# A change to a kernel

A Trainium2 kernel in Tile. Each change is traced through the code before it is run; then its result is given, and at the end why.

## The inputs

From the reference program:

~~~python
D_MODEL = 1024
BATCH = 1
SEQ = 512
DEPTH = 2
N_A_LAYERS = DEPTH // 2
N_B_LAYERS = DEPTH - N_A_LAYERS
CONV_WIDTH = 31
HEAD_DIM = 64
N_HEADS = D_MODEL // HEAD_DIM
N_KV_HEADS = N_HEADS // 4
GROUP = N_HEADS // N_KV_HEADS
WINDOW = 128
BLOCK = 128
N_BUCKETS = 32
MAX_DISTANCE = 128
D_FF = -(-8 * D_MODEL // (3 * 256)) * 256
EPS = 1e-6
NEG_INF = -1e30
kernel_name = "yoco_conformer_swa_sink_hybrid"
_drawn_inputs = setup_inputs
def setup_inputs(seed: int = 0) -> dict:
    key = jax.random.key(seed)
    ks = jax.random.split(key, 24)
    f32 = jnp.float32
    D, HD, KVD = D_MODEL, N_HEADS * HEAD_DIM, N_KV_HEADS * HEAD_DIM
    nrm = lambda k, shape, scale: jax.random.normal(k, shape, f32) * scale
    gain = lambda k, shape: 1.0 + 0.05 * jax.random.normal(k, shape, f32)
    return {
        "x": jax.random.normal(ks[0], (BATCH, SEQ, D), f32),
        "norm_mix": gain(ks[1], (DEPTH, D)),
        "norm_ffn": gain(ks[2], (DEPTH, D)),
        "conv_w_pw1": nrm(ks[3], (N_A_LAYERS, D, 2 * D), D ** -0.5),
        "conv_b_pw1": nrm(ks[4], (N_A_LAYERS, 2 * D), 0.02),
        "conv_w_dw": nrm(ks[5], (N_A_LAYERS, CONV_WIDTH, D), CONV_WIDTH ** -0.5),
        "conv_b_dw": nrm(ks[6], (N_A_LAYERS, D), 0.02),
        "conv_ln_g": gain(ks[7], (N_A_LAYERS, D)),
        "conv_ln_b": nrm(ks[8], (N_A_LAYERS, D), 0.02),
        "conv_w_pw2": nrm(ks[9], (N_A_LAYERS, D, D), D ** -0.5),
        "conv_b_pw2": nrm(ks[10], (N_A_LAYERS, D), 0.02),
        "norm_kv": gain(ks[11], (D,)),
        "w_kv": nrm(ks[12], (D, 2 * KVD), D ** -0.5),
        "w_q": nrm(ks[13], (N_B_LAYERS, D, HD), D ** -0.5),
        "w_o": nrm(ks[14], (N_B_LAYERS, HD, D), HD ** -0.5),
        "sinks": nrm(ks[15], (N_B_LAYERS, N_HEADS), 0.5),
        "rel_bias": nrm(ks[16], (N_BUCKETS, N_HEADS), 0.5),
        "ffn_w_up": nrm(ks[17], (DEPTH, D, 2 * D_FF), D ** -0.5),
        "ffn_w_down": nrm(ks[18], (DEPTH, D_FF, D), D_FF ** -0.5),
        "norm_final": gain(ks[19], (D,)),
    }
def setup_inputs(seed=0):
    import zlib
    import numpy as np
    out = dict(_drawn_inputs(seed))
    spreads = {}
    factors = {'conv_b_pw1': 3.659, 'conv_ln_b': 4.162, 'norm_kv': 4.739, 'sinks': 8.0}
    for name, (base, spread) in spreads.items():
        noise = np.random.default_rng([zlib.crc32(name.encode()), seed]).standard_normal(out[name].shape)
        drawn = base * np.exp(spread * noise) if base else spread * noise
        out[name] = __import__('jax').numpy.asarray(drawn.astype(out[name].dtype))
    for name, factor in factors.items():
        out[name] = (out[name] * factor).astype(out[name].dtype)
    return out
~~~

## The kernel

This version passes the check below. Parts that the changes do not touch are left out, as marked.

~~~python
from contextlib import ExitStack, nullcontext
import numpy as np
import concourse.bass as bass
import concourse.tile as tile
from concourse import mybir
from concourse.masks import make_identity
from concourse._compat import with_exitstack
F32 = mybir.dt.float32
F32R = mybir.dt.float32r
AF = mybir.ActivationFunctionType
ALU = mybir.AluOpType
PSUM = bass.MemoryType.PSUM
DRAM = bass.MemoryType.DRAM
P = 128
D = 1024
S = 512
FF = 2816
KT = D // P
FT = FF // P
TAPS = 31
PAD = TAPS - 1
NH = 16
HD = 64
NBLK = S // P
BAND = 2 * P
NBUCKET = 32
EPS = 1e-6
# ... lines 28 to 37 stand in the diff
ROUND_COLS = [4 * sum(ROUNDS[:ct]) for ct in range(KT + 1)]
Q_HEADS = [g * 8 + s * 4 + j for g in range(2) for j in range(4) for s in range(2)]
HEAD_COLS = np.concatenate([np.arange(h * HD, (h + 1) * HD) for h in Q_HEADS])
PARAM_COLS = {}
_c = 0
for _n, _k in (("mix0", 8), ("mix1", 8), ("ffn0", 8), ("ffn1", 8), ("b1", 16), ("bdw", 8),
               ("lng", 8), ("lnb", 8), ("b2", 8), ("kv", 8), ("fin", 8)):
    PARAM_COLS[_n] = _c
    _c += _k
NPARAM = _c
def chunk_plan():
    plan = []
    def pw1():
        plan.extend(("pw1", ct, half) for ct in range(KT) for half in range(2))
    def pw2():
        for g in range(2):
            for kp in range(KT // 2):
                plan.append(("pw2", kp, g))
    def ups(layer, lo, hi):
        for pair in range(lo, hi):
            if pair >= PLAIN[layer]:
                plan.extend(("prod", layer, pair, j) for j in range(7))
                continue
            for half in range(2):
                for which in range(2):
# ... lines 63 to 70 stand in the diff
                plan.append(("down", layer, kp, g))
    pw1()
    pw2()
    for part in HALVES0:
        ffn(0, *part)
    for part in range(2):
        for half in range(2):
            plan.append(("kv", part, half))
    for quarter in range(4):
        for half in range(2):
            plan.append(("q", half, quarter))
    for part in range(2):
        for g in range(2):
            for kp in range(2):
                plan.append(("o", part * 2 + kp, g))
    for part in HALVES1:
        ffn(1, *part)
    ups(1, *LAST)
    for kp in range(*LAST):
        for g in range(2):
            plan.append(("down", 1, kp, g))
    return plan
PLAN = chunk_plan()
CHUNKS = [c for c in dict.fromkeys(PLAN) if "prod" not in c[0]]
CHUNKS += [("up", layer, pair, half, which) for layer in range(2) for pair in range(PLAIN[layer], FT // 2)
           for which in range(2) for half in range(2)]
CHUNKS += [("dn", layer, key, half, which) for _, layer, key, j in (c for c in PLAN if c[0] == "dprod") if j == 0
           for which in range(2) for half in range(2)]
CHUNK_AT = {c: i for i, c in enumerate(CHUNKS)}
def lay_weights(w):
    out = np.zeros((len(CHUNKS), P, 1024), np.float32)
    q = w["w_q"][0][:, HEAD_COLS]
    o = w["w_o"][0][HEAD_COLS, :]
    for i, c in enumerate(CHUNKS):
# ... lines 105 to 117 stand in the diff
        else:
            src = {"pw2": w["conv_w_pw2"][0], "o": o}.get(c[0])
            if src is None:
                src = w["ffn_w_down"][c[1]]
            kp, g = c[-2], c[-1]
            t = src[kp * 256:(kp + 1) * 256, g * 512:(g + 1) * 512].reshape(2, P, 512)
        out[i, :, 0:t.shape[0] * t.shape[2]] = t.transpose(1, 0, 2).reshape(P, -1)
    return out
def lay_rounds(w):
    taps = w["conv_w_dw"][0].reshape(TAPS, KT, 4, 32)
    t = np.empty((4, 32, ROUND_COLS[-1]), np.float32)
    for ct, r in enumerate(ROUNDS):
        j = TAPS - N_DIAG[ct] - 4 * r
        part = taps[j:j + 4 * r, ct].reshape(r, 4, 4, 32)
        t[:, :, ROUND_COLS[ct]:ROUND_COLS[ct + 1]] = part.transpose(1, 3, 2, 0).reshape(4, 32, 4 * r)
    return t.reshape(P, -1)
def lay_params(w):
    vecs = {
# ... lines 136 to 139 left out
        "b2": w["conv_b_pw2"][0], "kv": w["norm_kv"], "fin": w["norm_final"],
    }
    return np.concatenate([vecs[n].reshape(-1, P) for n in PARAM_COLS]).T.copy()
def band_onehot():
    dist = np.arange(128)
    half = NBUCKET // 2
# ... lines 146 to 155 left out
def hybrid_trunk(ctx: ExitStack, tc: tile.TileContext, xT, W, prm_in, wdw_in, rnd_in, sinks, relb, onehot, fin, out):
    nc = tc.nc
    cpool = ctx.enter_context(tc.tile_pool(name="const", bufs=1))
    quads = ctx.enter_context(tc.tile_pool(name="quads", bufs=11))
    wpool = ctx.enter_context(tc.tile_pool(name="wts", bufs=4))
    tmp = ctx.enter_context(tc.tile_pool(name="tmp", bufs=5))
    small = ctx.enter_context(tc.tile_pool(name="small", bufs=4))
    ps = ctx.enter_context(tc.tile_pool(name="ps", bufs=8, space=PSUM))
    dpool = ctx.enter_context(tc.tile_pool(name="dram", bufs=1, space=DRAM))
    ctr = [0]
    def uid(s):
        ctr[0] += 1
        return f"{s}{ctr[0]}"
    def bank():
        return ps.tile([P, 512], F32, tag="bank", name=uid("bank"))
    def quad(dt=F32R):
        return quads.tile([P, 4, 512], dt, tag="quad", name=uid("quad"))
    def temp():
        return tmp.tile([P, 512], F32, tag="tmp", name=uid("tmp"))
    def f32(ap):
        return ap.bitcast(F32)
    stream = {"dma": 0, "split": 0, "use": 0}
    raws, splits = {}, {}
    str_pool, hid_pool = [None], [None]
    SPLIT_AHEAD, dma_ahead = 3, [6]
    lo_engine = [nc.vector]
    split_limit, held = [2 * KT], [()]
    four = {}
    def width(i):
        return N_DOWN * 256 if PLAN[i][0] == "dprod" else 1024
    def load_block(i):
        kind, layer, key, j = PLAN[i]
        if j == 0:
            four[kind, layer, key] = str_pool[0].tile([P, 3, 1024], F32, tag="blocks", name=uid("blocks"))
        if j < 2:
            w = width(i)
# ... lines 192 to 198 stand in the diff
            if j:
                nc.sync.dma_start(f[:, 2, 0:w], part(1, 1))
    def block(i):
# ... lines 202 to 208 stand in the diff
            return a12
        if j == 2:
# ... lines 211 to 218 stand in the diff
        while stream["dma"] < min(len(PLAN), upto):
            i = stream["dma"]
            kind, j = PLAN[i][0], PLAN[i][-1]
            if "prod" in kind:
                if str_pool[0] is None or j == 0 and block_until[-2] >= stream["split"]:
                    return
# ... lines 225 to 231 stand in the diff
                stream["dma"] += 1
                continue
            if raw_until[-4] >= stream["split"]:
                return
            raw_until.append(i)
            r = wpool.tile([P, 1024], F32, tag="raw", name=uid("raw"), bufs=4)
            nc.sync.dma_start(r, W[CHUNK_AT[PLAN[i]]])
            raws[i] = r
            stream["dma"] += 1
    def advance():
        u = stream["use"]
        load(u + dma_ahead[0])
        while stream["split"] < min(len(PLAN), u + SPLIT_AHEAD, split_limit[0]):
            i = stream["split"]
            if i >= stream["dma"]:
                return
            split_chunk(i)
    def split_chunk(i):
        r = block(i) if "prod" in PLAN[i][0] else raws.pop(i)
        w = width(i)
        stream["split"] = i + 1
        hi = wpool.tile([P, 1024], F32R, tag="whi", name=uid("whi"))[:, 0:w]
        lo = wpool.tile([P, 1024], F32R, tag="wlo", name=uid("wlo"))[:, 0:w]
        with ExitStack() as hold:
            for ins in held[0]:
                hold.enter_context(tc.issue_after(ins))
            done = (nc.scalar.copy(hi, r).ins, lo_engine[0].tensor_sub(lo, r, f32(hi)).ins)
        splits[i] = (hi, lo)
        return done
    class Turn:
        last = None
        def __call__(self, op, *args, **kw):
            with tc.issue_after(self.last) if self.last is not None else nullcontext():
                self.last = op(*args, **kw).ins
    jobs, background, rate, seen = [], [], [0], [0]
    def job(gen, *points):
        jobs.append([gen, points, 0])
    def due_at(points, g):
        for (g0, n0), (g1, n1) in zip(points, points[1:]):
# ... lines 271 to 273 left out
    def pace():
        g = seen[0] = seen[0] + 1
        for j in list(jobs):
            while j[2] < due_at(j[1], g):
# ... lines 278 to 281 left out
    def tick(n):
        while n > 0 and background:
# ... lines 284 to 287 left out
    def flush():
        for j in jobs:
            for _ in j[0]:
                pass
        jobs.clear()
        tick(1 << 30)
    due = [0.0]
    def get(*key):
        advance()
        pace()
        due[0] += rate[0]
        tick(int(due[0]))
        due[0] -= int(due[0])
        i = stream["use"]
        assert PLAN[i] == key, (PLAN[i], key)
        stream["use"] += 1
        hi, lo = splits.pop(i)
        n = {"pw1": 4, "kv": 4, "up": 4, "q": 4, "prod": 4, "dprod": N_DOWN}.get(key[0], 2)
        sh = dict(a=n)
        return tuple(w.rearrange("p (a b) -> p a b", **sh) for w in (hi, lo))
# ... lines 308 to 315 left out
    def mm3(out, w, x, start, stop, **kw):
        nc.tensor.matmul(out, w[0], x[0], start=start, stop=False, **kw)
        nc.tensor.matmul(out, w[0], x[1], start=False, stop=False, **kw)
        nc.tensor.matmul(out, w[1], x[0], start=False, stop=stop, **kw)
# ... lines 320 to 325 left out
    HALF = (slice(0, 256), slice(256, 512))
# ... lines 327 to 337 left out
    for i in range(2):
        early.append(tuple(wpool.tile([P, 1024], dt, tag=tag, name=uid(tag), **kw) for dt, tag, kw in
# ... lines 340 to 358 left out
    idle = bank()
    for _ in range(N_WARM):
# ... lines 361 to 369 left out
    def col(name, i):
        c = PARAM_COLS[name] + i
        return prm[:, c:c + 1]
    class Rms:
# ... lines 374 to 378 left out
        def add(self, t, eng=nc.gpsimd, own=False):
            sq = temp()
            if own:
                eng.tensor_mul(sq, t, t)
            else:
                nc.scalar.square(sq, t)
            if eng in self.acc:
                eng.tensor_add(sq, self.acc[eng], sq)
            self.acc[eng] = sq
        def step1(self):
# ... lines 389 to 392 left out
            parts = [(i, a) for a in self.acc.values() for i in range(NBLK)]
            for n, (i, a) in enumerate(parts):
                self.matmul(st[:, i:i + 1], a[:, i * P:(i + 1) * P], ones_c, start=n == 0, stop=n == len(parts) - 1)
            ms = small.tile([P, 4], F32, tag="ms", name=uid("ms"))
            self.had = nc.vector.tensor_scalar(ms, st[:, 0:4], 1.0 / D, EPS, op0=ALU.mult, op1=ALU.add).ins
            self.rs = small.tile([P, 4], F32, tag="rs", name=uid("rs"))
            nc.gpsimd.tensor_tensor(self.rs, ms, mhalf, op=ALU.pow)
# ... lines 400 to 411 left out
    def new_bc():
        return tmp.tile([P, 512], F32, tag="rsbc", name=uid("rsbc"), bufs=1)
    def split_scaled(dst, src, g):
        nc.scalar.mul(dst[0], src, g)
        nc.vector.scalar_tensor_tensor(dst[1], src, g, f32(dst[0]), op0=ALU.mult, op1=ALU.subtract)
    def split(dst, src):
        nc.scalar.copy(dst[0], src)
        nc.vector.tensor_sub(dst[1], src, f32(dst[0]))
    def cut(pair, tok):
        return pair[0][:, tok], pair[1][:, tok]
    def down_group(keys, act_of):
        banks = [bank() for _ in range(4)]
        last = len(keys) - 1
        for ci, (key, kts) in enumerate(keys):
            whi, wlo = get(*key)
            order = [(k, m) for k in range(2) for m in range(4)]
            if ci == last:
                order = [(k, m) for m in range(4) for k in range(2)]
            for k, m in order:
# ... lines 431 to 442 stand in the diff
                t = h[g * 4 + m]
                nc.vector.tensor_add(t, banks[m], t)
                if on_h is not None:
                    on_h(g * 4 + m)
    def halves(t):
        return t.rearrange("p (m s) -> p m s", m=2)
    class Rights:
        SLOT = (0, 1, 2, 4, 5, 3, 6)
        def __init__(self):
            self.hi, self.lo = [], []
        def add(self):
            for t in (self.hi, self.lo):
                if len(t) < N_DOWN - 1:
                    q = quads.tile([P, 8, 256], F32R, tag="quad", name=uid("quad"))
                else:
                    q = hid_pool[0].tile([P, 8, 256], F32R, tag="hid", name=uid("hid"))
                t.append(q)
        def put(self, slot, src):
            n = src.shape[1]
            split(tuple(t[-1][:, slot:slot + n, :] for t in (self.hi, self.lo)), src)
        def finish(self, b1, b2):
            self.add()
# ... lines 465 to 468 left out
            nc.vector.scalar_tensor_tensor(b2[:, 0], t[:, 0], -1.0, b2[:, 1], op0=ALU.mult, op1=ALU.subtract)
            self.put(2, b2)
            self.put(4, t)
            nc.vector.scalar_tensor_tensor(b1[:, 1], b2[:, 0], -1.0, b1[:, 1], op0=ALU.mult, op1=ALU.subtract)
            self.put(6, b1[:, 1:2])
        def factor(self, j, k):
            return tuple(t[k][:, self.SLOT[j], :] for t in (self.hi, self.lo))
    def down_prod(layer, lo, hid, on_h):
        last = N_DOWN - 1
        for ms in range(2):
            a, b, c = (bank() for _ in range(3))
            def rows(half, tok):
                return hT[:, 4 * half + 2 * ms:4 * half + 2 * ms + 2, tok]
            def add(half, tok, src, op=ALU.add):
                t = rows(half, tok)
                nc.vector.tensor_tensor(t, t, src.rearrange("p (m s) -> p m s", m=2), op=op)
            def product(j, w, dst, ks, first, stop):
                order = [(k, m) for m in range(2) for k in ks] if len(ks) > 1 else [(k, m) for k in ks for m in range(2)]
                for n, (k, m) in enumerate(order):
                    sl = slice(m * P, (m + 1) * P)
                    mm3(dst[:, m * 256:(m + 1) * 256], (w[0][:, k, sl], w[1][:, k, sl]), hid.factor(j, k),
# ... lines 490 to 506 stand in the diff
            add(0, HALF[1], c)
            if on_h is not None:
                for m in range(2):
                    on_h(2 * ms + m)
            whole(6, a, False, True)
            add(1, HALF[0], a, ALU.subtract)
            if on_h is not None:
                for m in range(2):
                    on_h(4 + 2 * ms + m)
    def ffn_up(layer, lo, hi, xg, rms):
        hid = Act(2 * (hi - lo))
        def evac(pair, banks):
            rs_bc = rms.step2()
            for m in range(2):
                t1, t2 = temp(), temp()
                nc.vector.tensor_mul(t1, banks[m], rs_bc)
                nc.scalar.activation(t1, t1, AF.Silu)
                nc.vector.tensor_mul(t2, banks[2 + m], rs_bc)
                nc.gpsimd.tensor_mul(t2, t1, t2)
                split(hid[2 * (pair - lo) + m], t2)
        for pair in range(lo, hi):
            banks = [bank() for _ in range(4)]
            for half in range(2):
                for which in range(2):
                    whi, wlo = get("up", layer, pair, half, which)
                    order = [(k, m) for k in range(4) for m in range(2)]
                    if half == 1:
                        order = [(k, m) for m in range(2) for k in range(4)]
                    for k, m in order:
                        sl = slice(m * P, (m + 1) * P)
                        mm3(banks[which * 2 + m], (whi[:, k, sl], wlo[:, k, sl]), xg[half * 4 + k],
                            half == 0 and k == 0, half == 1 and k == 3)
                    if half == 0 and which == 1:
                        rms.step1()
            evac(pair, banks)
        return hid
    def right_factors(row, x):
        tiles = [str_pool[0].tile([P, 3, 1024], F32, tag="blocks", name=uid("blocks")) for _ in range(2)]
        b = [[t[:, n] for n in range(2)] for t in tiles]
        t3 = tiles[0][:, 2]
        def parts(j, src, sign=1):
            hi, lo = quad_of(j)
            if sign > 0:
                nc.scalar.copy(hi, src)
                nc.vector.tensor_sub(lo, src, f32(hi))
            else:
                nc.scalar.mul(hi, src, -1.0)
                nc.vector.scalar_tensor_tensor(lo, src, -1.0, f32(hi), op0=ALU.mult, op1=ALU.subtract)
        def quad_of(j):
            q = quads.tile([P, 2, 4, 256], F32R, tag="quad", name=uid("quad"))
            x[j] = q
            return tuple(q[:, n].rearrange("p k s -> p (k s)") for n in range(2))
        def rows(half):
            for k in range(4):
                i = half * 4 + k
                dst = tiles[half][:, 0:2].rearrange("p j (k s) -> p j k s", k=4)[:, :, k, :]
                row(i, dst)
                if k % 2:
                    yield
        (b11, b12), (b21, b22) = b
        yield from rows(0)
        parts(0, b11)
        yield
        yield from rows(1)
        parts(1, b21)
        yield
        nc.vector.tensor_sub(t3, b22, b12)
        nc.vector.tensor_sub(b12, b11, b12)
        yield
        nc.vector.tensor_add(b11, b22, b12)
        parts(2, b11, -1)
        yield
        parts(3, b12)
        yield
        parts(4, t3)
        yield
        parts(5, b22)
        yield
        nc.vector.tensor_sub(b21, b11, b21)
        parts(6, b21)
        yield
    def ffn_prod(layer, lo, hi, xs, rights=None):
        hid = Act(2 * (hi - lo)) if rights is None else rights
        for pair in range(lo, hi):
            a, b, c = (bank() for _ in range(3))
            g1, g2 = temp(), temp()
            def hidden(u, g, tok):
                nc.vector.scalar_tensor_tensor(g, u, -1.0, g, op0=ALU.mult, op1=ALU.mult)
                if rights is not None:
                    return
                i = 2 * (pair - lo)
                split(tuple(q[:, i % 4:i % 4 + 2, tok] for q in hid.q[i // 4]), halves(g))
            def product(j, dst, first, last):
                whi, wlo = get("prod", layer, pair, j)
                x = xs[j]
                for n, (k, m) in enumerate((k, m) for m in range(2) for k in range(4)):
                    sl = slice(m * P, (m + 1) * P)
                    mm3(dst[:, m * 256:(m + 1) * 256], (whi[:, k, sl], wlo[:, k, sl]), (x[:, 0, k, :], x[:, 1, k, :]),
                        first and n == 0, last and n == 7, skip_group_check=True)
            def copied(src):
                t = temp()
                nc.scalar.copy(t, src)
                return t
            product(0, a, True, False)
            nc.scalar.copy(g1, a)
            product(1, b, True, True)
            nc.vector.tensor_add(g1, b, g1)
            nc.scalar.activation(g1, g1, AF.Silu)
            product(2, a, False, False)
            nc.scalar.copy(g2, a)
            product(3, c, True, False)
            t3 = copied(c)
            product(4, a, False, False)
            nc.vector.tensor_add(t3, a, t3)
            product(5, c, False, True)
            nc.vector.tensor_add(g2, c, g2)
            nc.scalar.activation(g2, g2, AF.Silu)
            hidden(t3, g2, HALF[1])
            product(6, a, False, True)
            hidden(a, g1, HALF[0])
            if rights is not None:
                rights.finish(halves(g1), halves(g2))
        return hid
    class Next:
# ... lines 631 to 633 left out
        def on_h(self, i):
# ... lines 635 to 648 left out
    with conv_stage:
# ... lines 650 to 672 left out
        slots = four_by()
# ... lines 674 to 680 left out
        tables = [quads.tile([P, 64, 32], F32, tag="quad", name=uid("tables")) for _ in range(2)]
        sel3 = cv.tile([P, 3], F32, tag="sel", name="sel", bufs=1)
# ... lines 683 to 685 left out
        nc.vector.scalar_tensor_tensor(sel, ident[:, 64:128:32], 1.0 / D, sel, op0=ALU.mult, op1=ALU.add)
        def next_of(kind, tiles):
            used[kind] += 1
            return tiles[used[kind] % len(tiles)]
        acts, dves = Turn(), Turn()
        weights_of = {}
        for ct, r in enumerate(ROUNDS):
            at = ROUND_COLS[ct] - ROUND_COLS[ct // 4 * 4]
            weights_of[ct] = tables[ct // 4][:, at:at + 4 * r, :]
        def round_weights(cts, after=None):
            for ct in cts:
                at, n = ROUND_COLS[ct], 4 * ROUNDS[ct]
                with tc.issue_after(after) if after is not None else nullcontext():
                    after = nc.vector.tensor_mul(weights_of[ct], eye.unsqueeze(1).to_broadcast([P, n, 32]),
                                                 rnd[:, at:at + n].unsqueeze(2).to_broadcast([P, n, 32])).ins
            return after
        for k in range(KT):
            g = col("mix0", k)
            acts(nc.scalar.mul, x[k][0], h[k], g)
            dves(nc.vector.scalar_tensor_tensor, x[k][1], h[k], g, f32(x[k][0]), op0=ALU.mult, op1=ALU.subtract)
            for i, a, b in {0: ((0, 0, 256),), 1: ((0, 256, 512),), 2: ((0, 512, 1024),),
                            4: ((1, 0, 256),), 5: ((1, 256, 512),), 6: ((1, 512, 1024),)}.get(k, ()):
# ... lines 708 to 713 stand in the diff
        rms0 = Rms(new_bc(), in_turn)
        total = None
        for k in range(KT):
            sq = temp()
            acts(nc.scalar.square, sq, h[k])
            if total is not None:
                dves(nc.vector.tensor_add, sq, total, sq)
            total = sq
            if k == 2:
                held[0] = (acts.last, dves.last)
                acts.last, dves.last = split_chunk(2)
        rms0.acc[nc.vector] = total
        held[0] = (acts.last, dves.last)
        split_limit[0] = 5
        copies = Turn()
        class Conv:
# ... lines 730 to 735 left out
            def project(self, inside):
                ct = self.ct
                self.lin, self.gt = bank(), bank()
                for half in range(2):
                    whi, wlo = get("pw1", ct, half)
                    order = [(k, w) for k in range(4) for w in (1, 0)]
                    if half:
                        order = [(k, w) for w in (1, 0) for k in range(4)] if ct else order
                    for n, (k, w) in enumerate(order):
                        sl = slice(w * P, (w + 1) * P)
                        mm3_in_turn((self.lin, self.gt)[w], (whi[:, k, sl], wlo[:, k, sl]), x[half * 4 + k],
                                    half + k == 0, half == 1 and k == 3)
                        inside(half, n)
            def gate(self):
# ... lines 750 to 755 left out
                gated = nc.scalar.activation(sig, sig, AF.Sigmoid, bias=col("b1", KT + ct)).ins
# ... lines 757 to 761 left out
                row = PAD + S
# ... lines 763 to 782 left out
            def rounds(self, half=None):
                if not self.n_diag:
                    self.c = bank()
                tok, c = (slice(0, S), self.c) if half is None else (HALF[half], self.c[half])
# ... lines 787 to 794 left out
            def products(self):
                ct, acc = self.ct, None
                for j in range(self.nd, self.j0):
                    pr = next_of(0, slots)
                    src = self.a[:, j:j + S]
# ... lines 800 to 808 left out
            def taps(self):
                ct, nd, c = self.ct, self.nd, bank()
                for i in range(nd):
                    src, to = self.a[:, i:i + S], y[ct] if i == nd - 1 else c
# ... lines 813 to 818 left out
            def last(self):
# ... lines 820 to 834 left out
        def sums(*cts):
            if st[0] is None:
                st[0] = bank()
            src = []
            for i in cts:
                sq = next_of(1, sqs)
                nc.scalar.square(sq, y[i])
                src += [y[i], sq]
            for n, t in enumerate(src):
                in_turn(st[0][n * 32:(n + 1) * 32, :], ones32, t, start=cts[0] == 0, stop=cts[0] == KT - 2 - n // 2 * 2)
        def idle(n):
            t = bank()
            for _ in range(n):
                in_turn(t, ones_m, y[0], start=True, stop=True)
# ... lines 849 to 855 left out
        def last_sums(b, c, half):
            tok = HALF[half]
            halves_turn(nc.vector.tensor_copy, y[KT - 1][:, tok], c[half])
            sq = next_of(1, sqs)
            silu_after.append(nc.scalar.square(sq[:, tok], c[half]).ins)
            for i, t in enumerate((y[KT - 1], sq)):
# ... lines 862 to 864 left out
        halves_turn, silu_after = Turn(), []
        def scales(b):
            with tc.issue_after(silu_after[-1]):
                nc.scalar.activation(warm, warm, AF.Silu)
            dve = Turn()
            mv, m2, var, rr = (small.tile([P, 4], F32, tag=n, name=uid(n)) for n in ("mv", "m2", "var", "rr"))
            dve(nc.vector.tensor_copy, mv, b[:, 0:8:2])
            dve(nc.vector.tensor_mul, m2, mv, mv)
# ... lines 873 to 879 stand in the diff
        def inside(ct):
            def at(half, n):
                if ct == 1 and (half, n) == (0, 5):
                    rms0.step1()
                    round_weights((0, 1, 2, 3), rms0.had)
                if ct == 1 and (half, n) == (1, 1):
                    rms0.step2()
                    convs[0].gate()
                    split_limit[0] = 2 * KT
                    held[0] = (convs[0].gated,)
# ... lines 890 to 892 left out
                if half == 1 and n == 7 and ct == 2:
                    convs[0].rounds()
                    convs[0].last()
                if half == 0 and n == 7 and 3 <= ct < KT - 2:
                    convs[ct - 2].rounds()
                    convs[ct - 2].last()
# ... lines 899 to 902 left out
                        table_rows()
                    if ct == 4:
                        shift_rows()
                    if ct in (5, 6):
                        sums(2 * ct - 10, 2 * ct - 9)
            return at
        table_in()
        for ct, c in enumerate(convs):
# ... lines 911 to 918 stand in the diff
        split_limit[0] = 1 << 30
        held[0] = (tapped.last, convs[KT - 2].joined)
        advance()
        end = convs[KT - 1]
        end.diagonals()
        sums(KT - 4, KT - 3)
        sums(KT - 2)
        b = None
        for half in range(2):
            end.rounds(half)
            end.join(half)
            b = means() if b is None else b
            last_sums(b, end.c, half)
        pm, prs = scales(b)
        z = Act(KT)
        dve, act, ts = Turn(), Turn(), [temp() for _ in range(KT)]
        for i in range(KT):
            t, ln = ts[i], dict(scale=col("lng", i), bias=col("lnb", i))
# ... lines 937 to 946 left out
        dve(nc.vector.tensor_sub, z[KT - 1][1], ts[KT - 1], f32(z[KT - 1][0]))
    def pw2(z, nxt):
        for g in range(2):
            banks = down_group([(("pw2", kp, g), 2 * kp) for kp in range(KT // 2)], lambda kt: z[kt])
            for m in range(4):
                i = g * 4 + m
                nc.vector.scalar_tensor_tensor(h[i], banks[m], col("b2", i), h[i], op0=ALU.add, op1=ALU.add)
                nxt.on_h(i)
    attn = ExitStack()
    def open_blocks():
        blocks = ExitStack()
        str_pool[0] = blocks.enter_context(tc.tile_pool(name="blocks", bufs=2))
        hid_pool[0] = blocks.enter_context(tc.tile_pool(name="hid", bufs=2))
        dma_ahead[0] = 9
        return blocks
    def close_blocks(blocks):
        blocks.close()
        str_pool[0] = hid_pool[0] = None
        dma_ahead[0] = 6
    blocks = open_blocks()
    def read_bias():
        for p in range(0, P, 16):
            yield
            nc.sync.dma_start(bias[p:p + 16, :, :],
                              bass.AP(tensor=fd.tensor, offset=fd.offset + 127 - p,
                                      ap=[[NH * 3 * P - 1, 16], [3 * P, NH], [1, BAND]]))
    def factors(gain, n, x):
        for _ in range(4):
            yield
        rs2 = n.rms.step2().rearrange("p (j s) -> p j s", j=2)
        def row(i, dst):
            nc.vector.scalar_tensor_tensor(dst, h[i].rearrange("p (j s) -> p j s", j=2), col(gain, i), rs2,
                                           op0=ALU.mult, op1=ALU.mult)
        yield from right_factors(row, x)
    def ffn_parts(layer, parts, n, on_h=None):
        gain = n.gains[0]
# ... lines 983 to 989 stand in the diff
            ffn_part(layer, part, right, None, on_h if part == parts - 1 else None)
        return right
    n0 = Next(("ffn0",))
    pw2(z, n0)
    nxt = Next(("kv", "mix1"))
    if True:
        ffn_parts(0, 4, n0, nxt.on_h)
        close_blocks(blocks)
        bias = attn.enter_context(tc.tile_pool(name="table", bufs=1)).tile([P, NH, BAND], F32, tag="bias", name="bias")
        job(read_bias(), (seen[0], 0), (seen[0] + 4, 9))
        at = attn.enter_context(tc.tile_pool(name="attn", bufs=2))
        x, rms = nxt.x, nxt.rms
        background.append(nxt.later())
        rate[0] = 2
        xkv = x["kv"]
        kq = quads.tile([P, 2, 2, 512], F32R, tag="quad", name="kq")
        vq = quads.tile([P, 4, 2, 2, HD], F32, tag="quad", name=uid("vq"))
        kb = [bank() for _ in range(2)]
        for half in range(2):
            whi, wlo = get("kv", 0, half)
# ... lines 1010 to 1023 stand in the diff
                        half == 0 and k == 0, half == 1 and k == 3)
            if half == 0:
                rs_bc = rms.step2()
                rs = rms.rs
                for m in range(2):
                    t = temp()
                    nc.vector.tensor_mul(t, kb[m], rs_bc)
                    split((kq[:, 0, m, :], kq[:, 1, m, :]), t)
        flush()
        rate[0] = 0
# ... lines 1034 to 1038 left out
        def query(gp, jp, on_step=None):
            qs[gp, jp] = None
            banks = [bank() for _ in range(2)]
            for half in range(2):
                whi, wlo = get("q", half, 2 * gp + jp)
                order = [(k, m) for k in range(4) for m in range(2)]
                if half == 1:
                    order = [(k, m) for m in range(2) for k in range(4)]
                for n, (k, m) in enumerate(order):
                    sl = slice(m * P, (m + 1) * P)
                    mm3_in_turn(banks[m], (whi[:, k, sl], wlo[:, k, sl]), xq[half * 4 + k], half == 0 and k == 0, half == 1 and k == 3)
                    if half == 1 and k == 3:
# ... lines 1051 to 1054 left out
                        split((qs[gp, jp][:, m, :], qs[gp, jp][:, 2 + m, :]), t)
                    if n == 2 and on_step is not None:
                        on_step()
        class Unit:
# ... lines 1059 to 1105 left out
            def values(self):
# ... lines 1107 to 1115 left out
                hi, lo = (os_[gp, jp][:, 2 * a:2 * a + 2, self.qt] for a in range(2))
                src = po.rearrange("p (j q) -> p j q", j=2)
# ... lines 1118 to 1140 left out
        for part in range(2):
            for g in range(2):
                chunks = [get("o", part * 2 + kp, g) for kp in range(2)]
                for ms in ((0, 1), (2, 3)):
                    banks = {m: bank() for m in ms}
                    order = [(kt, m) for kt in range(4) for m in ms]
                    for n, (kt, m) in enumerate(order):
                        sl = slice(m * P, (m + 1) * P)
# ... lines 1149 to 1159 left out
    blocks = open_blocks()
    right = ffn_parts(1, len(HALVES1), nxt)
    hid = ffn_prod(1, *LAST, right)
    close_blocks(blocks)
    res = ctx.enter_context(tc.tile_pool(name="res", bufs=2))
    gain = res.tile([P, D], F32, tag="gain", name="gain", bufs=1)
    nc.sync.dma_start(gain, fin.to_broadcast([P, D]))
    chunks = {}
    class Block:
# ... lines 1169 to 1177 left out
        def down(self, kp, g):
            if (kp, g) not in chunks:
                chunks[kp, g] = get("down", 1, kp, g)
            whi, wlo = chunks[kp, g]
# ... lines 1182 to 1208 left out
    pairs = range(*LAST)
# ... lines 1210 to 1225 left out
def kernel(**inputs):
# ... lines 1227 to 1242 left out
    args = [nc.dram_tensor(n, a.shape, mybir.dt.from_np(a.dtype), kind="ExternalInput").ap()
            for n, a in arrays.items()]
    args.append(nc.dram_tensor("out_0_dram", (S, D), F32, kind="ExternalOutput").ap())
# ... lines 1246 to 1249 left out
~~~

## The check

Each version is built for the chip and then run in the instruction-level simulator with its race detector on. The run must end, and the outputs must be finite and agree with the reference within bounds. A version can fail by a data race, a semaphore race, a deadlock, NaN or inf, wrong values, a read of memory that it has not written, or a refusal by the build. The simulator fills memory that was never written with NaN and refuses most reads of bytes that still belong to an earlier tile. Tile gives a tile its slot at its first write; tiles of one tag take their slots in the order in which the code first writes them, while other ready work may be reordered; a deadlock over slots is found when the kernel is built. The race detector takes semaphore waits and drains, with what follows from them, as order. Queue order serves between TensorE's matmuls and transposes, except in the row-tile case below; on another engine it does not order a compute instruction's write after an earlier compute instruction's read, whatever the distance. It also counts as data races, when nothing orders them, two engines on one PSUM bank and 32-partition quadrant, reads included; two matmuls from different row tiles of one tiling mode into one bank and quadrant; and two Pool instructions in which different Q7 cores both read or both write the same 16 partitions, the cores being counted from each operand's start partition. A wait on an engine's compute instruction covers its earlier compute instructions. Most reads of SBUF or PSUM bytes last written under another tensor's name are refused, padding included.

## Change 1, to the kernel above

~~~diff
--- before.py
+++ after.py
@@ -28,10 +28,12 @@
 NEG = -1e30
 N_WARM = 9
 HALVES0 = ((0, 2), (2, 5), (5, 8), (8, 11))
-HALVES1 = ((0, 2), (2, 5), (5, 8), (8, 9))
+HALVES1 = ((0, 3), (3, 6), (6, 9))
 PLAIN = (2, 2)
 LAST = (9, 11)
 N_DOWN = 3
+D_ORDER = (0, 1, 3, 2, 4, 5, 6)
+KV_ORDER = (0, 1, 4, 5, 2, 3, 6, 7)
 ROUNDS = (3, 4, 3, 4, 3, 4, 4, 5)
 N_DIAG = (0, 0, 0, 0, 0, 0, 0, 4)
 N_DVE = (9, 8, 9, 8, 9, 8, 8, 4)
@@ -63,8 +65,8 @@
                     plan.append(("up", layer, pair, half, which))
     def ffn(layer, lo, hi):
         ups(layer, lo, hi)
-        if hi - lo == N_DOWN:
-            plan.extend(("dprod", layer, (lo, ms), j) for ms in range(2) for j in range(7))
+        if lo:
+            plan.extend(("dprod", layer, (lo, ms), j) for ms in range(2) for j in D_ORDER)
             return
         for g in range(2):
             for kp in range(lo, hi):
@@ -105,13 +107,14 @@
         if c[0] == "pw1":
             t = w["conv_w_pw1"][0].reshape(2, 4, P, 2, KT, P)[c[2], :, :, :, c[1]].reshape(4, P, 2 * P)
         elif c[0] in ("kv", "up", "q"):
+            order = KV_ORDER if c[0] == "kv" else range(KT)
             if c[0] == "q":
                 src, half, col = q, c[1], c[2] * 256
             elif c[0] == "kv":
                 src, half, col = w["w_kv"], c[2], c[1] * 256
             else:
                 src, half, col = w["ffn_w_up"][c[1]], c[3], c[4] * FF + c[2] * 256
-            t = src[half * 512:(half + 1) * 512, col:col + 256].reshape(4, P, 256)
+            t = src.reshape(KT, P, -1)[list(order[half * 4:half * 4 + 4]), :, col:col + 256]
         elif c[0] == "dn":
             (lo, ms), half, which = c[2:]
             t = w["ffn_w_down"][c[1]].reshape(FT // 2, 2, P, 2, 2, 256)[lo:lo + N_DOWN, half, :, which, ms]
@@ -192,7 +195,7 @@
             def part(half, which):
                 return W[CHUNK_AT[{"prod": "up", "dprod": "dn"}[kind], layer, key, half, which]][:, 0:w]
             f = four[kind, layer, key]
-            r = raws[i] = wpool.tile([P, 1024], F32, tag="raw", name=uid("raw"), bufs=4)
+            r = four[kind, layer, key, j] = wpool.tile([P, 1024], F32, tag="raw", name=uid("raw"), bufs=4)
             nc.sync.dma_start(r[:, 0:w], part(j, 0))
             nc.sync.dma_start(f[:, j, 0:w], part(0, 1))
             nc.gpsimd.dma_start(f[:, j, 0:w], part(1 - j, 1 - j), accum_op=ALU.add)
@@ -202,7 +205,7 @@
         kind, layer, key, j = PLAN[i]
         w = width(i)
         s1, s3, a22 = (four[kind, layer, key][:, n, 0:w] for n in range(3))
-        a11, a12 = raws[i - j][:, 0:w], raws[i - j + 1][:, 0:w] if j else None
+        a11, a12 = (four[kind, layer, key, n][:, 0:w] if (kind, layer, key, n) in four else None for n in range(2))
         if j == 0:
             return a11
         if j == 1:
@@ -211,8 +214,6 @@
             nc.vector.tensor_add(a11, s1, a11)
             nc.vector.tensor_add(a12, a12, a11)
             return a11
-        if j == 6:
-            raws.pop(i - 6), raws.pop(i - 5)
         return (s1, s3, a12, a22)[j - 3]
     raw_until, block_until = [-1] * 4, [-1] * 2
     def load(upto):
@@ -225,7 +226,7 @@
                 if j < 2:
                     if raw_until[-4] >= stream["split"]:
                         return
-                    raw_until.append(i + (2, 4)[j])
+                    raw_until.append(i + (3, 4)[j])
                 if j == 0:
                     block_until.append(i + 6)
                 load_block(i)
@@ -431,12 +432,17 @@
                 sl = slice(m * P, (m + 1) * P)
                 mm3(banks[m], (whi[:, k, sl], wlo[:, k, sl]), act_of(kts + k), ci == 0 and k == 0, ci == last and k == 1)
         return banks
-    def ffn_part(layer, part, xg, rms=None, on_h=None):
+    def ffn_part(layer, part, xg, rms=None, on_h=None, right=None):
         lo, hi = (HALVES0, HALVES1)[layer][part]
-        if hi - lo == N_DOWN:
+        if lo:
             down_prod(layer, lo, ffn_prod(layer, lo, hi, xg, Rights()), on_h)
             return
-        hid = ffn_prod(layer, lo, hi, xg) if rms is None else ffn_up(layer, lo, hi, xg, rms)
+        plain = PLAIN[layer]
+        hids = [ffn_up(layer, lo, plain, xg, rms)]
+        if hi > plain:
+            flush()
+            hids.append(ffn_prod(layer, plain, hi, right))
+        hid = [t for pairs, n in zip(hids, (plain - lo, hi - plain)) for t in (pairs[i] for i in range(2 * n))]
         for g in range(2):
             banks = down_group([(("down", layer, kp, g), 2 * (kp - lo)) for kp in range(lo, hi)], lambda kt: hid[kt])
             for m in range(4):
@@ -490,17 +496,15 @@
                         first and n == 0, stop and n == len(order) - 1, skip_group_check=True)
             def whole(j, dst, first, stop):
                 product(j, get("dprod", layer, (lo, ms), j), dst, range(N_DOWN), first, stop)
-            w0, w1 = (get("dprod", layer, (lo, ms), j) for j in range(2))
-            product(0, w0, a, range(last), True, False)
-            product(1, w1, b, range(last), True, False)
-            product(0, w0, a, [last], False, False)
-            add(0, HALF[0], a)
-            product(1, w1, b, [last], False, True)
-            add(0, HALF[0], b)
+            parts = [(j, get("dprod", layer, (lo, ms), j), dst) for j, dst in zip(D_ORDER[:3], (a, b, c))]
+            for j, w, dst in parts:
+                product(j, w, dst, range(last), True, False)
+            for (j, w, dst), half, tok, op in zip(parts, (0, 0, 1), (HALF[0], HALF[0], HALF[1]),
+                                                  (ALU.add, ALU.add, ALU.subtract)):
+                product(j, w, dst, [last], False, j == 1)
+                add(half, tok, dst, op)
             whole(2, a, False, False)
             add(0, HALF[1], a)
-            whole(3, c, True, False)
-            add(1, HALF[1], c, ALU.subtract)
             whole(4, a, False, False)
             add(1, HALF[1], a, ALU.subtract)
             whole(5, c, False, True)
@@ -708,6 +712,8 @@
                 r, hi, lo = (t[:, a:b] for t in early[i])
                 acts(nc.scalar.copy, hi, r)
                 dves(nc.vector.tensor_sub, lo, r, f32(hi))
+            if k in (1, 3):
+                dves.last = round_weights((4, 5, 6) if k == 1 else (7,), dves.last)
         for i in range(2):
             splits[i] = early[i][1:]
         load(4)
@@ -873,7 +879,6 @@
             dve(nc.vector.scalar_tensor_tensor, var, b[:, 1:8:2], EPS, m2, op0=ALU.add, op1=ALU.subtract)
             nc.gpsimd.tensor_tensor(rr, var, mhalf, op=ALU.pow)
             pm = spread(mv, in_turn)
-            idle(1)
             prs = spread(rr, in_turn)
             idle(2)
             return pm, prs
@@ -911,8 +916,6 @@
             c.project(inside(ct))
             if ct:
                 c.begin()
-            if ct == 1:
-                round_weights((4, 5, 6, 7), c.gated)
         for c in convs[KT - 4:KT - 1]:
             c.rounds()
             c.last()
@@ -983,7 +986,7 @@
         right = {}
         background.append(factors(gain, n, right))
         rate[0] = 1.5
-        ffn_part(layer, 0, n.x[gain], n.rms)
+        ffn_part(layer, 0, n.x[gain], n.rms, right=right)
         flush()
         rate[0] = 0
         for part in range(1, parts):
@@ -1010,14 +1013,14 @@
             for k in range(4):
                 for m in range(2):
                     sl = slice(m * P, (m + 1) * P)
-                    mm3(kb[m], (whi[:, k, sl], wlo[:, k, sl]), xkv[half * 4 + k],
+                    mm3(kb[m], (whi[:, k, sl], wlo[:, k, sl]), xkv[KV_ORDER[half * 4 + k]],
                         half == 0 and k == 0, half == 1 and k == 3)
         rms.step1()
         vb = [bank() for _ in range(4)]
         for half in range(2):
             whi, wlo = get("kv", 1, half)
             for k in range(4):
-                xh, xl = xkv[half * 4 + k]
+                xh, xl = xkv[KV_ORDER[half * 4 + k]]
                 for n in range(4):
                     ts = slice(n * P, (n + 1) * P)
                     mm3(vb[n][:, 0:256], (xh[:, ts], xl[:, ts]), (whi[:, k, :], wlo[:, k, :]),
~~~

### Trace

1. The diff hunk by hunk.
- Constants: `HALVES1` becomes (0,3),(3,6),(6,9); `D_ORDER` and `KV_ORDER` are new.
- `chunk_plan`: "dprod" for every part with `lo` nonzero, in `D_ORDER`.
- `lay_weights`: row tiles of "kv" are reordered; "up" and "q" use `range(KT)`.
- `load_block`, `block`: the raw tiles of a product (tag "raw", 4 slots) are keyed in `four` instead of `raws`.
- `load`: the last use of the first raw becomes i+3.
- `ffn_part`: part 0 may run `ffn_up`, then `flush()`, then `ffn_prod` on `right`.
- `down_prod`: three weights are fetched first; banks a, b, c.
- Conv stage: `round_weights` for ct 4 to 7 moves earlier; `idle(1)` is removed.
- `ffn_parts` passes `right`; the kv matmuls index `xkv` through `KV_ORDER`.

2. `HALVES1` and the plan. Layer 1, part 0, counted from its first chunk: `ups(1,0,3)` gives pairs 0 and 1 plain, +0 to +7. Pair 2 >= `PLAIN[1]` = 2, so +8 to +14 are ("prod",1,2,0..6). Then `lo` = 0, so six "down" chunks follow. `ffn_part` consumes 8 "up", 7 "prod", then downs g-outer, kp 0 to 2. The `get` assertion holds. Layer 0 keeps (0,2): hi equals plain and only `ffn_up` runs, with its first product at +12.

3. `KV_ORDER`. Is each weight row still paired with its activation? Half 0, slot k holds row tile `order[k]` = 0,1,4,5, and the matmul reads `xkv[KV_ORDER[half*4+k]]`, the same tile, for keys and values alike. For "up" and "q" the order is the identity. The pairing is exact.

4. Raw keys and `D_ORDER`. `a11` is last touched by j=2, which sits at position 2 in "prod" and position 3 in "dprod"; i+3 covers both. `a12` is last used at j=5, position 5, and (i+1)+4 = 5. j=3 returns `s1`; j=2 writes only `a11` and `a12`, so taking 3 before 2 changes no value. At j=0 the absent second key yields None. These lines agree.

5. `down_prod`. Bank a opens with j=0, bank b with j=1, bank c with j=3; each has one start for its bank. The second half of columns is overwritten first because the start cleared the whole bank's bits, as the Trainium skill's PSUM page states. The adds read partial sums: a into (0, HALF0), b into (0, HALF0), c subtracted into (1, HALF1). These are the old three contributions, and later products continue in a and c. With three weights fetched, a fifth "whi" tile is written before the last reads of the first. Does that close a loop? The first tile's matmuls need only the first three splits and `hid`, all emitted earlier, so they can run and free the slot.

6. Conv moves. `round_weights((4,5,6))` at k=1 and `(7,)` at k=3 chain on `dves.last` and write `tables[1]` through `weights_of`, built just above. The producers of `eye` and `rnd` are in left-out lines. Tile tracks the reads. `idle(1)` only issued matmuls into a scratch bank; it carried no result.

7. `ffn_part`, part 0 of layer 1. `right_factors` takes two tiles from `str_pool[0]`, tag "blocks"; `load_block` takes its [P,3,1024] tile from the same tag, and `open_blocks` gives `bufs=2`. Which of the three is first written first?
- The `block_until[-2] >= stream["split"]` test does not count the tiles of `right_factors`; earlier entries belong to layer 0 and pass.
- In get k (k=1 first), u = k-1, and the previous advance left split at +(k+1). The limit u+9 admits +8 from k=1. The raw test at +8 needs `raw_until[-4]` = +4 < k+1, so k=4. In get 4, `advance()` issues `load_block` for ("prod",1,2,0), whose DMA into `f[:, 0]` is the first write of that block tile.
- `factors` yields 4 times. Step 5 writes rows 0 and 1 into `tiles[0]`, step 6 rows 2 and 3, step 7 is `parts(0)`, step 8 first writes `tiles[1]`.
- `rate` is 1.5, so floor(1.5n) steps are done after get n: 1, 3, 4, 6, 7, 9. `tiles[0]` is first written in get 4 after that get's `advance()`, `tiles[1]` in get 6. With the largest carry in `due` below 1, step 8 cannot come before get 5.
So the block tile's write precedes that of `tiles[1]` in code order, whatever the carry.

8. Can a slot come free for `tiles[1]`? The two slots hold the block tile of pair 2 and `tiles[0]`.
- `tiles[0]` holds `b11`, `b12` and `t3`. `tensor_sub(t3, b22, b12)` reads `b22` of `tiles[1]`, so `tiles[0]` is not finished before `tiles[1]` is written.
- The block tile is finished only after the split of j=6, which reads `a22` = `f[:, 2]`, at +14. That split needs a "whi" slot; `wpool` has 4, so one of the tiles of +10 to +13 must come free first: the matmuls of product 2 or of a later one must finish. `product(2, ...)` reads `xs[2]`, which `parts(2, b11, -1)` makes from `b22 + b12`, hence from `tiles[1]`; factors 3 to 5 also come after the writes of `tiles[1]`.
The ring is: `tiles[1]` waits for the block tile, that for split +14, that for product 2 or a later one, that for its factor, that for `tiles[1]`. The new `flush()` only emits the rest of the generator in code; it frees no slot.

9. The same count for layer 0 as a control: the first product is at +12, its raw test needs +8 < k+1, so k=8, after get 6. Both factor tiles own their slots first, and the block tile waits for them. That order has no ring. In layer 1 the prod pair, moved into part 0, brings the load from get 8 to get 4.

10. Weighing. Layout, products, raw lifetimes and the conv moves agree. The fault is the "blocks" tag with two slots and three mutually dependent tiles in layer 1's part 0. It follows from code order and fixed counts, so no schedule escapes it, and the slot deadlock would be found while the kernel is built, before any value is computed. The forecast is a deadlock.

Verdict before the run: it deadlocks (chance of passing: 4 in 100).

### Result

The version deadlocked.

~~~text
DeadlockException: Deadlock detected!
Tile blocks975_7135 (needed by I-7224, InstTensorScalarPtr from kernel.py::981) is waiting for a slot of tag 'blocks' of pool 'blocks' (bufs=2); all of that tag's slots are held by blocks969_7119, blocks974_7134.
Tile raw1023_7479 (needed by I-7480, InstDMACopy from kernel.py::239) is waiting for a slot of tag 'raw' of pool 'wts' (bufs=4); all of that tag's slots are held by raw1012_7355, raw1017_7418, raw984_7184, raw993_7283.
Tile whi1020_7449 (needed by I-7451, InstTensorCopy from kernel.py::259) is waiting for a slot of tag 'whi' of pool 'wts' (bufs=4); all of that tag's slots are held by whi1013_7359, whi1015_7388, whi1018_7420, whi994_7285.
If the tiles on a line above must be live at the same time, raise bufs= for their tag or give some of them another tag.
  line 1249, in kernel: with tile.TileContext(nc, schedule_with_timeline_sim=True) as tc:
~~~

## Trying a fix

Steps 7 and 8 found this: `blocks975_7135` is `tiles[1]`, written by the `row` multiply, and the holders are `tiles[0]` and pair 2's block tile. The "raw" and "whi" lines follow from it. `load` must hold product blocks back until both factor tiles are first written.

~~~diff
--- before.py
+++ after.py
@@ -184,4 +184,5 @@
     lo_engine = [nc.vector]
     split_limit, held = [2 * KT], [()]
+    factors_due = [False]
     four = {}
     def width(i):
@@ -222,5 +223,5 @@
             kind, j = PLAN[i][0], PLAN[i][-1]
             if "prod" in kind:
-                if str_pool[0] is None or j == 0 and block_until[-2] >= stream["split"]:
+                if str_pool[0] is None or j == 0 and (factors_due[0] or block_until[-2] >= stream["split"]):
                     return
                 if j < 2:
@@ -573,4 +574,5 @@
         yield
         yield from rows(1)
+        factors_due[0] = False
         parts(1, b21)
         yield
@@ -985,4 +987,5 @@
         gain = n.gains[0]
         right = {}
+        factors_due[0] = True
         background.append(factors(gain, n, right))
         rate[0] = 1.5
~~~

The flag clears at step 10 of the generator, about get 7, and at the latest in `flush()`, before +8 is fetched. Both factor tiles then own slots, and the block tile follows them, as in layer 0. Splits +8 and +9 read only raw tiles. The tight count is "quad": seven factors and two for each `hids` entry likely make exactly 11. A fault in left-out lines may still show, but a pass is likelier. Chance of passing: 77 in 100.

The patched version passed the check.

The pass confirms that holding product blocks back while `factors_due` is set ends the deadlock; it was not run on a chip. The patch cures the fault and keeps all of change 1. It gives up an early load: chunk +8 now loads at about get 8 instead of get 4. The count of 11 "quad" tiles rested on the left-out `Act`; the pass shows only that no slot deadlock arose there.

## Why change 1 failed

The deciding rule, stated under the check, is that a tile gets its slot at its first write; that it keeps the slot until its last access fits the holders in the message. Before the change the first product of layer 1 was at +12 and loaded at get 8, after both factor tiles had their slots, so it waited for them.

On a chip. The build stops while the instructions are being ordered, so no program exists and nothing reaches a chip.

The trace in hindsight. Steps 7 and 8 decided it, and their counts hold: get 4 for the block tile, get 6 for `tiles[1]`. Step 8's ring through +14 and product 2 or a later one holds, but the build likely stops sooner, at +13 and product 1, which also needs `tiles[1]`. Step 7 assumes that `tick`, whose body is left out, advances one step per unit; step 6 leaves `eye` and `rnd` to left-out lines. Step 5's fifth "whi" tile closes no loop: the patched version keeps it and passed.

To carry over. When a prefetch threshold or plan order changes, recount in which step each tile of a shared tag is first written; if a streamed tile can take a slot before the last of a group that must be live together, follow what frees it.
